# A change to a kernel

A Trainium2 kernel in Tile. Each change is traced through the code before it is run; then its result is given, and at the end why.

## The inputs

From the reference program:

~~~python
D_MODEL = 1024
BATCH = 1
SEQ = 1024
DEPTH = 1
HEAD_DIM = 64
A_HEADS = 8
A_Q_RANK = 256
A_V_LATENT = 128
IDX_HEADS = 8
IDX_DIM = 64
B_HEADS = 8
D_FF = 2816
MAX_TOPK = 256
Q_BLOCK = 128
ROPE_THETA = 10000.0
EPS = 1e-6
A_WIDTH = A_HEADS * HEAD_DIM
B_WIDTH = B_HEADS * HEAD_DIM
IN_SPLITS = (A_Q_RANK, HEAD_DIM, A_V_LATENT, IDX_DIM, IDX_HEADS,
             B_WIDTH, B_WIDTH, B_WIDTH, D_MODEL, D_MODEL)
IN_COLS = sum(IN_SPLITS)
kernel_name = 'hybrid_dsa_stickbreak_macaron'
_drawn_inputs = setup_inputs
def setup_inputs(seed: int = 0) -> dict:
    key = jax.random.key(seed)
    ks = jax.random.split(key, 24)
    f32 = jnp.float32
    def w(k, shape, fan_in):
        return jax.random.normal(k, shape, f32) * (fan_in ** -0.5)
    def gain(k, shape):
        return 1.0 + 0.02 * jax.random.normal(k, shape, f32)
    L = DEPTH
    return {
        'x': jax.random.normal(ks[0], (BATCH, SEQ, D_MODEL), f32),
        'positions': jnp.broadcast_to(jnp.arange(SEQ, dtype=jnp.int32), (BATCH, SEQ)),
        'g_ffn1': gain(ks[1], (L, D_MODEL)),
        'w1_gate': w(ks[2], (L, D_MODEL, D_FF), D_MODEL),
        'w1_up': w(ks[3], (L, D_MODEL, D_FF), D_MODEL),
        'w1_down': w(ks[4], (L, D_FF, D_MODEL), D_FF),
        'g_mix': gain(ks[5], (L, D_MODEL)),
        'w_in': w(ks[6], (L, D_MODEL, IN_COLS), D_MODEL),
        'g_cq': gain(ks[7], (L, A_Q_RANK)),
        'w_uq_a': w(ks[8], (L, A_Q_RANK, A_WIDTH), A_Q_RANK),
        'w_q_idx': w(ks[9], (L, A_Q_RANK, IDX_HEADS * IDX_DIM), A_Q_RANK),
        'g_q_a': gain(ks[10], (L, HEAD_DIM)),
        'g_k_a': gain(ks[11], (L, HEAD_DIM)),
        'w_uv_a': w(ks[12], (L, A_HEADS, A_V_LATENT, HEAD_DIM), A_V_LATENT),
        'w_o_a': w(ks[13], (L, A_WIDTH, D_MODEL), A_WIDTH),
        'w_o_b': w(ks[14], (L, B_WIDTH, D_MODEL), B_WIDTH),
        'w_out': w(ks[15], (L, D_MODEL, D_MODEL), D_MODEL),
        'g_ffn2': gain(ks[16], (L, D_MODEL)),
        'w2_gate': w(ks[17], (L, D_MODEL, D_FF), D_MODEL),
        'w2_up': w(ks[18], (L, D_MODEL, D_FF), D_MODEL),
        'w2_down': w(ks[19], (L, D_FF, D_MODEL), D_FF),
    }
def setup_inputs(seed=0):
    import zlib
    import numpy as np
    out = dict(_drawn_inputs(seed))
    spreads = {}
    factors = {'g_ffn1': 5.455, 'g_mix': 5.095, 'g_cq': 8.0, 'g_q_a': 8.0, 'g_k_a': 8.0, 'g_ffn2': 7.616}
    for name, (base, spread) in spreads.items():
        noise = np.random.default_rng([zlib.crc32(name.encode()), seed]).standard_normal(out[name].shape)
        drawn = base * np.exp(spread * noise) if base else spread * noise
        out[name] = __import__('jax').numpy.asarray(drawn.astype(out[name].dtype))
    for name, factor in factors.items():
        out[name] = (out[name] * factor).astype(out[name].dtype)
    return out
~~~

## The kernel

This version passes the check below. Parts that the changes do not touch are left out, as marked.

~~~python
from contextlib import ExitStack
from collections import defaultdict
from math import prod
import concourse.bass as bass
import concourse.tile as tile
from concourse import mybir
from concourse._compat import with_exitstack
from concourse.masks import make_identity
F32 = mybir.dt.float32
F32R = mybir.dt.float32r
# ... lines 11 to 16 stand in the diff
PSUM = bass.MemoryType.PSUM
DRAM = bass.MemoryType.DRAM
P = 128
S = 1024
D = 1024
NT = S // P
ND = D // P
# ... lines 24 to 36 left out
def _pieces(value, quantum_bits):
    out, rest = [], value
    for q in quantum_bits:
        c = round(rest * 2.0 ** q) / 2.0 ** q
        out.append(c)
        rest -= c
    out.append(rest)
    return out
def f32(ap):
    return ap.bitcast(F32)
def bc(ap, axis, n):
    a = ap.unsqueeze(axis)
    shape = list(a.shape)
    shape[axis] = n
    return a.to_broadcast(shape)
class Ring:
    def __init__(self, pool, tag, bufs, shape=(P, 512), dt=F32):
        self.pool, self.tag, self.bufs, self.shape, self.dt, self.live = pool, tag, bufs, list(shape), dt, []
# ... lines 55 to 88 stand in the diff
            if isinstance(n, str):
# ... lines 90 to 116 stand in the diff
def trunk(ctx, tc, x, positions, g_ffn1, w1_gate, w1_up, w1_down, g_mix, w_in, g_cq, w_uq_a, w_q_idx,
          g_q_a, g_k_a, w_uv_a, w_o_a, w_o_b, w_out, g_ffn2, w2_gate, w2_up, w2_down, inv_freq, out):
    nc = tc.nc
    cst = ctx.enter_context(tc.tile_pool(name="cst", bufs=1))
    small = ctx.enter_context(tc.tile_pool(name="small", bufs=4))
    dram = ctx.enter_context(tc.tile_pool(name="dram", bufs=1, space=DRAM))
    outer = ctx.enter_context(tc.tile_pool(name="outer", bufs=1))
    def rawt(name, shape=(P, 1024), dt=F32):
        return outer.tile(list(shape), dt, tag="raw", name=name, bufs=2)
    def wt(name):
        return outer.tile([P, 1024], F32R, tag="w", name=name, bufs=4)
    def ht(name, dt=F32R):
        return outer.tile([P, 1024], dt, tag="h", name=name, bufs=16)
# ... lines 130 to 139 left out
    gcol1 = column(g_ffn1, ND, "gcol1")
    gcolm = column(g_mix, ND, "gcolm")
    gcol2 = column(g_ffn2, ND, "gcol2")
    gcolq = column(g_cq, QR // P, "gcolq")
    def rsqrt(ss, n, dim):
        ms = sm("ms", n)
        nc.vector.tensor_scalar(ms, ss, 1.0 / dim, EPS, op0=ALU.mult, op1=ALU.add)
# ... lines 147 to 149 left out
    def split(src, nm, view=None, rawt=rawt, wt=wt):
        raw = rawt(nm + "r")
        rv, n = (raw, 1024) if view is None else view(raw)
        nc.sync.dma_start(rv, src)
        wh = wt(nm + "h")
        nc.scalar.activation(wh[:, 0:n], raw[:, 0:n], AF.Copy)
        wl = wt(nm + "l")
        nc.gpsimd.tensor_tensor(wl[:, 0:n], raw[:, 0:n], f32(wh[:, 0:n]), op=ALU.subtract)
        return wh, wl
# ... lines 159 to 166 left out
    def norm_t(xs, gcol, psum, pool, nm):
        hi = [ht(f"{nm}hi{k}") for k in range(ND)]
        lo = [ht(f"{nm}lo{k}") for k in range(ND)]
# ... lines 170 to 190 left out
        def s(name, dt=F32):
            return pool.tile([P, 1024], dt, tag="s", name=nm + name)
# ... lines 193 to 252 left out
    qkd = {nm: dram.tile([512, S], F32, name=f"{nm}d") for nm in ("qh", "ql", "kh", "kl")}
# ... lines 254 to 257 left out
    vad = [dram.tile([P, S], F32, name=f"va{p}d") for p in "hl"]
# ... lines 259 to 261 left out
    with tc.tile_pool(name="s1", bufs=25) as pool, tc.tile_pool(name="ps1", bufs=2, space=PSUM) as psum:
        xs = []
        for t in range(NT):
            xt = pool.tile([P, 1024], F32, tag="s", name=f"x{t}")
            nc.sync.dma_start(xt, x[0, t * P:(t + 1) * P, :])
            xs.append(xt)
        hi, lo = norm_t(xs, gcol1, psum, pool, "a")
        ffn(xs, hi, lo, w1_gate, w1_up, w1_down, psum, pool, "a")
# ... lines 270 to 280 left out
    fp = tc.tile_pool(name="sf", bufs=1)
    fps = tc.tile_pool(name="psf", bufs=2, space=PSUM)
# ... lines 283 to 288 stand in the diff
        def wqk(pr, base):
            return wcols(w_in, base + pr * P, P, 0, ND, f"wqk{base}{pr}")
        def proj_v(n):
            W = [wcols(w_in, C_VB + n * 256, 256, 4 * j, 4, f"wvb{n}{j}") for j in range(2)]
            for t in range(NT):
                m = slice(t * P, (t + 1) * P)
                yield W[0][1], W[1][1], fbank
                ps = fbank("psvb")[:, 0:256]
# ... lines 297 to 303 stand in the diff
                p3 = ps.rearrange("p (h d) -> p h d", h=4)
                nc.scalar.activation(e4[:, :, 0, :], p3, AF.Copy)
                nc.vector.tensor_sub(e4[:, :, 1, :], p3, f32(e4[:, :, 0, :]))
                nc.sync.dma_start(vd[m, n * 512:n * 512 + 512], f32(ev))
            weave.mark(f"v{n}", vd)
        def fproj(W, half):
            wh, wl = W
            cols = slice(half * 512, half * 512 + 512)
            ps = fbank("psf")
# ... lines 313 to 319 stand in the diff
            yield from proj_v(0)
            todo = [(pr, w) for pr in range(4) for w in ((C_QB, "qh", "ql", HD ** -0.5), (C_KB, "kh", "kl", 1.0))]
            nxt = wqk(todo[0][0], todo[0][1][0])
            for n, (pr, (base, nh_, nl_, sc)) in enumerate(todo):
                W, nxt = nxt, wqk(todo[n + 1][0], todo[n + 1][1][0]) if n + 1 < len(todo) and n != 3 else None
                for half in range(2):
                    yield W[1], fbank
                    ps, cols = yield from fproj(W, half)
                    th, tl_ = evr("evh"), evr("evl")
                    nc.scalar.activation(th, ps, AF.Copy, scale=sc)
                    nc.vector.scalar_tensor_tensor(tl_, ps, sc, f32(th), op0=ALU.mult, op1=ALU.subtract)
                    nc.sync.dma_start(qkd[nh_][pr * P:(pr + 1) * P, cols], f32(th))
                    nc.sync.dma_start(qkd[nl_][pr * P:(pr + 1) * P, cols], f32(tl_))
                if n % 2:
                    weave.mark(f"qk{pr}", qkd["kl"], qkd["kh"], qkd["qh"], qkd["ql"])
                if n == 3:
                    yield from proj_v(1)
                    nxt = wqk(todo[4][0], todo[4][1][0])
            wg = lambda g: wcols(w_in, C_GA + g * P, P, 0, ND, f"wg{g}")
            nxt = wg(0)
# ... lines 340 to 345 stand in the diff
                    ps, cols = yield from fproj(W, half)
                    ev = f32(evr("evg"))
                    nc.scalar.activation(ev, ps, AF.Copy if g >= 2 * ND - LEFT else AF.Sigmoid)
                    nc.sync.dma_start(gd[g * P:(g + 1) * P, cols], ev)
        def topk(group, gi):
            n = len(group)
            def tl(name, dt=F32):
                return cst.tile([P, n], dt, name=f"{name}{gi}")
            cnt, sig, kth, thr = tl("cnt"), tl("sig"), tl("kth"), tl("thr")
# ... lines 355 to 366 stand in the diff
            for b, i in enumerate(group):
                nk = (i + 1) * P
                a, d = (2 * TOPK - 1.0 - nk) / 2, (nk + 1.0) / 2
                c = slice(b, b + 1)
# ... lines 371 to 402 stand in the diff
            nc.vector.tensor_scalar(lo16, lo16, 1, None, op0=ALU.add)
            nc.vector.tensor_scalar(m, lo16, 16, None, op0=ALU.logical_shift_right)
            nc.vector.tensor_tensor(hi16, hi16, m, op=ALU.add)
            nc.vector.tensor_scalar(lo16, lo16, 0xFFFF, None, op0=ALU.bitwise_and)
            nc.vector.scalar_tensor_tensor(cand, hi16, 16, lo16, op0=ALU.logical_shift_left, op1=ALU.bitwise_or)
            Tf, cf = T.bitcast(F32), cand.bitcast(F32)
            count(ALU.is_ge, cf)
            fix = tl("fix")
            nc.vector.tensor_tensor(fix, cnt, kth, op=ALU.is_ge)
            nc.vector.tensor_tensor(cf, cf, Tf, op=ALU.subtract)
            nc.vector.tensor_tensor(cf, cf, fix, op=ALU.mult)
            nc.vector.tensor_tensor(Tf, Tf, cf, op=ALU.add)
            nc.vector.tensor_mul(Tf, Tf, sig)
            flip()
            rem = tl("rem")
# ... lines 418 to 425 stand in the diff
                nc.vector.tensor_scalar(rem[:, c], cnt[:, c], -1.0, float(TOPK), op0=ALU.mult, op1=ALU.add)
# ... lines 427 to 433 stand in the diff
        late = {}
        more = [topk(groups[0], 0), topk(groups[1], 1), fillers()]
        with tc.tile_pool(name="s2", bufs=1) as pool, tc.tile_pool(name="ps2", bufs=2, space=PSUM) as psum:
            def s(name, tag="s", bufs=2, dt=F32, shape=(P, 1024)):
                return pool.tile(list(shape), dt, tag=tag, name=name, bufs=bufs)
            bank, pbank, dbank = Ring(psum, "q", 2), Ring(psum, "p", 2), Ring(psum, "dot", 2)
            NW = 264
            mw = dict(rawt=lambda name: s(name, "rawM", 1, shape=(P, 4 * NW)),
# ... lines 442 to 449 left out
            posi = cst.tile([P, NT], I32, name="posi")
# ... lines 451 to 460 left out
            ang, n_, nh, nl = (tmp[:, j * 256:(j + 1) * 256] for j in range(4))
# ... lines 462 to 464 left out
            nc.vector.tensor_scalar(n_, ang, 1.0 / TWO_PI, MAG, op0=ALU.mult, op1=ALU.add)
            nc.vector.tensor_scalar(n_, n_, -MAG, None, op0=ALU.add)
            nc.vector.tensor_scalar(nh, n_, 1.0 / 2048, MAG, op0=ALU.mult, op1=ALU.add)
            nc.vector.tensor_scalar(nh, nh, -MAG, 2048.0, op0=ALU.add, op1=ALU.mult)
            nc.vector.tensor_sub(nl, n_, nh)
            for c in _pieces(TWO_PI, (10, 23, 36)):
                for part in (nh, nl):
                    nc.vector.scalar_tensor_tensor(ang, part, -c, ang, op0=ALU.mult, op1=ALU.add)
# ... lines 473 to 496 left out
            def latents():
                for half in range(2):
                    cqn = s(f"cqn{half}", "s")
                    for q in range(4):
                        t = 4 * half + q
                        m = slice(t * P, (t + 1) * P)
                        yield Wcq[0][1], Wcq[1][1], bank
                        ps = bank("pscq")
                        for k in range(ND):
                            wh, wl = (w[:, (k % 4) * QR:(k % 4 + 1) * QR] for w in Wcq[k // 4])
                            mm3(ps[:, 0:QR], h2h[k][:, m], h2l[k][:, m], wh, wl, k == 0, k == ND - 1)
                        c = cqn[:, q * QR:(q + 1) * QR]
                        ss = sm("ss")
                        nc.scalar.activation(c, ps[:, 0:QR], AF.Square, accum_out=ss)
                        rs = rsqrt(ss, 1, QR)
                        nc.vector.tensor_scalar(c, ps[:, 0:QR], rs, None, op0=ALU.mult)
                    cols = slice(half * 512, half * 512 + 512)
                    for j in range(2):
                        yield cqn, pbank
                        ps = pbank("pscqt")
                        for q in range(4):
                            nc.tensor.transpose(ps[:, q * P:(q + 1) * P], cqn[:, q * QR + j * P:q * QR + (j + 1) * P], ident)
                        nc.scalar.activation(cqh[j][:, cols], ps, AF.Copy, scale=gcolq[:, j:j + 1])
                        nc.vector.scalar_tensor_tensor(cql[j][:, cols], ps, gcolq[:, j:j + 1], f32(cqh[j][:, cols]),
                                                       op0=ALU.mult, op1=ALU.subtract)
                    weave.mark(f"cq{half}", cql[0], cql[1])
            def keys():
# ... lines 524 to 527 left out
                for t in range(NT):
# ... lines 529 to 535 left out
                    va = s("va", "va", 2, F32R, (P, 2 * P))
# ... lines 537 to 542 left out
                for a, nm in ((1, "i"), (0, "a")):
# ... lines 544 to 553 left out
                    p1 = t1[:, 0:512].rearrange("p (t d) -> p t d", t=NT)
                    p2 = t1[:, 512:1024].rearrange("p (t d) -> p t d", t=NT)
                    nc.vector.tensor_mul(p1, KK4[:, :, a, :], cos2)
                    nc.vector.tensor_mul(p2.rearrange("p t (s d) -> p t s d", s=2),
# ... lines 558 to 560 left out
                    nc.vector.tensor_add(kd.rearrange("p (t a d) -> p t a d", t=NT, a=2), bc(p1, 2, 2), bc(p2, 2, 2))
                    if a:
                        kh, kl = (s(f"ki{p}", "ki", 2, F32R) for p in "hl")
                    for half in range(2):
# ... lines 565 to 569 left out
                        cols = slice(half * 512, half * 512 + 512)
# ... lines 571 to 580 left out
                    if a:
                        KX["h"], KX["l"] = kh, kl
                        weave.mark("kidx", kh, kl)
            def qstack(W, t, ct, st, norm, nm):
                m = slice(t * P, (t + 1) * P)
                yield W[1], f"cq{t // 4}", bank
                ps = bank("psq")
# ... lines 588 to 594 stand in the diff
                    nc.scalar.activation(p1, ps, AF.Square)
                    ss = sm("ss8", H)
                    nc.vector.tensor_reduce(ss, v(p1), axis=AX.X, op=ALU.add)
                    rs = rsqrt(ss, H, HD)
                nc.vector.tensor_mul(v(p1), v(ps), bc(ct[:, t, :], 1, H))
                nc.vector.tensor_mul(v4(p2), v4(ps)[:, :, ::-1, :],
                                     bc(st[:, t, :].rearrange("p (s d) -> p s d", s=2), 1, H))
# ... lines 602 to 608 stand in the diff
                    nc.tensor.transpose(ps[:, j * P:(j + 1) * P], p1[:, j * P:(j + 1) * P], ident)
                Q4 = QS.rearrange("p (j e t) -> p j e t", j=4, e=2)
                ps4 = ps.rearrange("p (j t) -> p j t", j=4)
                for e in range(2):
                    z, y = slice(e * HD, (e + 1) * HD), slice((1 - e) * HD, (2 - e) * HD)
                    nc.scalar.activation(Q4[z, :, e], ps4[z], AF.Copy)
                    nc.vector.tensor_sub(Q4[y, :, e], ps4[z], f32(Q4[z, :, e]))
                return QS
            QI = {}
            def index_queries():
                yield "ka"
                W = wcols(w_q_idx, 0, 512, 0, 2, "wqi", **mw)
                for n, i in enumerate(order):
                    if n > 1:
                        yield f"score{order[n - 2]}"
                    QI[i] = yield from qstack(W, i, cos2, sin2, False, "qsi")
                    weave.mark(f"qi{i}", QI[i])
                weave.mark("wqi")
            def indexer():
                for n, i in enumerate(order):
                    yield "kidx", f"qi{i}"
                    nk = (i + 1) * P
                    acc = spool.tile([P, nk], F32, name=f"u{i}")
                    for h in range(H):
                        for c0 in range(0, nk, 512):
                            w = min(512, nk - c0)
                            yield dbank
                            ps = dbank("psdot")
                            lh = QI[i][:, h * P:(h + 1) * P]
                            x = max(w, 256)
                            nc.tensor.matmul(ps[:, 0:x], lh, KX["h"][:, c0:c0 + x], start=True, stop=False)
                            nc.tensor.matmul(ps[:, 0:x], lh, KX["l"][:, c0:c0 + x], start=False, stop=True)
                            r = s("relu", "relu", 3, shape=(P, 512))[:, 0:w]
                            nc.scalar.activation(r, ps[:, 0:w], AF.Relu)
                            wv, ac = WI[:, i, h:h + 1], acc[:, c0:c0 + w]
                            if h == 0:
                                nc.vector.tensor_scalar(ac, r, wv, None, op0=ALU.mult)
                            else:
                                nc.vector.scalar_tensor_tensor(ac, r, wv, ac, op0=ALU.mult, op1=ALU.add)
                    nc.gpsimd.affine_select(acc[:, i * P:nk], acc[:, i * P:nk], pattern=[[-1, P]], compare_op=ALU.is_ge,
                                            fill=LOW, base=0, channel_multiplier=1)
                    score[i] = acc
                    weave.mark(f"score{i}", acc)
            def queries():
                yield "wqi"
                W = wcols(w_uq_a, 0, 512, 0, 2, "wuq", **mw)
                for t in range(NT):
                    QS = yield from qstack(W, t, qcos, qsin, True, "qsa")
                    nc.sync.dma_start(qad[t * P:(t + 1) * P, :], f32(QS))
            print("A0", dict(weave.free)); weave.run([latents(), keys(), indexer(), index_queries(), queries()], more)
# ... lines 659 to 668 stand in the diff
            nc.vector.tensor_copy(eye, ident)
            nc.gpsimd.affine_select(hidden, hidden, pattern=[[-1, P]], compare_op=ALU.is_gt, fill=NEG, base=0,
                                    channel_multiplier=1)
            work = [(h, c) for h in range(H) for c in (1, 0)]
            A = {}
            def sticks():
                n = 0
                for h, c in work:
                    r = slice(h * HD, (h + 1) * HD)
                    if c:
                        yield f"qk{h // 2}"
                        qs, kh, kl = (s(nm, nm, 2, F32R) for nm in ("qs", "kkh", "kkl"))
                        for a, nm in enumerate("hl"):
                            z = slice(a * HD, (a + 1) * HD)
                            nc.sync.dma_start(f32(qs[z, :]), qkd["q" + nm][r, :])
                            nc.sync.dma_start(f32(kh[z, :]), qkd["kh"][r, :])
# ... lines 685 to 693 stand in the diff
                            yield qs, kh, kl, zbank
                            zp = zbank("psz")
                            lq = qs[:, i * P:(i + 1) * P]
                            nc.tensor.matmul(zp[:, 0:x], lq, kh[:, c0:c0 + x], start=True, stop=False)
                            if c0 + w == nk:
                                nc.tensor.matmul(zp[:, w - P:w], eye, hidden, start=False, stop=False,
                                                 skip_group_check=True)
                            nc.tensor.matmul(zp[:, 0:x], lq, kl[:, c0:c0 + x], start=False, stop=True)
                            nc.scalar.activation(left[:, c0:c0 + w], zp[:, 0:w], AF.Sigmoid, scale=-1.0)
                            nc.scalar.activation(a[:, c0:c0 + w], zp[:, 0:w], AF.Sigmoid)
                        back = left[:, 0:nk][:, ::-1]
                        nc.vector.tensor_tensor_scan(back, back, back, 1.0, op0=ALU.mult, op1=ALU.bypass)
                        nc.vector.tensor_mul(a[:, 0:nk - 1], a[:, 0:nk - 1], left[:, 1:nk])
                        A[n] = a
                        weave.mark(f"s{n}", a)
                        n += 1
            def values():
                n = 0
                for h, c in work:
# ... lines 713 to 720 left out
                    def product(j, off, pt):
                        kc = slice(j * P, (j + 1) * P)
# ... lines 723 to 726 left out
                    for j in range(4 * c + 4):
# ... lines 728 to 733 left out
                        if j >= 4 * c:
                            weave.mark(f"a{n + lo_}")
# ... lines 736 to 744 left out
                    yt = s("yt", "yt", 1, shape=(P, 512))[0:HD]
                    nc.scalar.activation(yt, yp[HD:P, :], AF.Copy)
                    nc.vector.tensor_add(yt, yp[0:HD, :], yt)
                    nc.sync.dma_start(ybd[h * HD:(h + 1) * HD, c * 512:c * 512 + 512], yt)
                    n += 4
            weave.mark("stick")
            def until(name):
                yield name
            print("B0", dict(weave.free)); weave.run([values(), sticks(), *more[:2], until("tail")], more[2:])
        scoped.close()
        ybh = [ht(f"ybh{p}") for p in range(4)]
        ybl = [ht(f"ybl{p}") for p in range(4)]
        yah = [ht(f"yah{p}") for p in range(4)]
        yal = [ht(f"yal{p}") for p in range(4)]
        with tc.tile_pool(name="s4", bufs=1) as pool, tc.tile_pool(name="ps4", bufs=2, space=PSUM) as psum:
            def s(name, tag="s", bufs=6, dt=F32, shape=(P, 1024)):
# ... lines 761 to 766 stand in the diff
            for t, d in ((kah, kad[0]), (kal, kad[1]), (vah, vad[0]), (val, vad[1])):
                nc.sync.dma_start(f32(t), d)
# ... lines 769 to 775 left out
            nc.gpsimd.tensor_tensor(uvl, raw, f32(uvh), op=ALU.subtract)
            E, OT = {}, {}
            def logits():
                n = 0
                for i in range(NT):
                    nk = (i + 1) * P
                    bias = s("bias", "bias", 2, BF16)
                    if i >= 2:
                        nc.sync.dma_start(bias[:, 0:nk], bd[:, boff[i]:boff[i] + nk])
                    else:
                        zero = s("zero", "zero", 1, BF16, (P, 256))
                        nc.vector.memset(zero[:, 0:nk], 0.0)
                        nc.gpsimd.affine_select(bias[:, 0:nk], zero[:, 0:nk], pattern=[[-1, nk]], compare_op=ALU.is_ge,
                                                fill=NEG, base=i * P, channel_multiplier=1)
                    QS = s("qsa", "qs", 2, F32R)
                    nc.sync.dma_start(f32(QS), qad[i * P:(i + 1) * P, :])
                    for h in range(H):
# ... lines 793 to 796 left out
                        for g, c0 in enumerate(range(0, nk, 512)):
                            yield QS, kal, lbank
                            lp = lbank("psL")
                            n_ = min(512, nk - c0)
                            w = max(n_, 256)
# ... lines 802 to 817 left out
            def latent_values():
# ... lines 819 to 857 left out
            def head_values():
                for i in range(1, NT, 2):
                    yield f"o{i}"
                    cols = slice((i - 1) * P, (i + 1) * P)
                    for pr in range(4):
                        yield fbank
                        yp = fbank("psya")[:, 0:256]
                        for e in range(2):
                            h = 2 * pr + e
                            oh, ol = (a[:, (h % 4) * 256:(h % 4 + 1) * 256] for a in OT[i // 2, h // 4])
                            hc = slice(h * P, (h + 1) * P)
                            mm3(yp, uvh[:, hc], uvl[:, hc], oh, ol, e == 0, e == 1)
                        nc.scalar.activation(yah[pr][:, cols], yp, AF.Copy)
                        nc.vector.tensor_sub(yal[pr][:, cols], yp, f32(yah[pr][:, cols]))
                    weave.mark(f"ya{i}")
            def other_output():
                for p in range(4):
                    yr = s("ybr", "ybr", 1)
                    nc.sync.dma_start(yr, ybd[p * P:(p + 1) * P, :])
                    nc.scalar.activation(ybh[p], yr, AF.Copy)
                    nc.gpsimd.tensor_tensor(ybl[p], yr, f32(ybh[p]), op=ALU.subtract)
                wob = lambda d: wcols(w_o_b, d * P, 2 * P, 0, 4, f"wob{d}")
                nxt = wob(0)
                for d in range(0, ND, 2):
                    W, nxt = nxt, wob(d + 2) if d + 2 < ND else None
                    wh, wl = W
                    for e in range(2):
                        for half in range(2):
                            yield wl, ybl[3], fbank
                            cols = slice(half * 512, half * 512 + 512)
                            ps = fbank("psob")
                            for k in range(4):
                                c = slice((2 * k + e) * P, (2 * k + e + 1) * P)
                                mm3(ps, wh[:, c], wl[:, c], ybh[k][:, cols], ybl[k][:, cols], k == 0, k == 3)
                                if k < 3:
                                    yield
                            ob = f32(evr("ob"))
                            nc.scalar.activation(ob, ps, AF.Copy)
                            nc.sync.dma_start(obd[(d + e) * P:(d + e + 1) * P, cols], ob)
            print("C0", dict(weave.free)); weave.run([head_values(), latent_values(), logits()] + more[2:] + [other_output()], [])
    print("C1", dict(weave.free)); print({k:round(v) for k,v in weave.marks.items()})
    with tc.tile_pool(name="s6", bufs=25) as pool, tc.tile_pool(name="ps6", bufs=2, space=PSUM) as psum:
        xs = []
        for t in range(NT):
            xt = pool.tile([P, 1024], F32, tag="s", name=f"x2{t}")
            nc.sync.dma_start(xt, xd[t * P:(t + 1) * P, :])
            xs.append(xt)
        MH, ML = [], []
        for d in range(0, ND, 2):
            wh, wl = wcols(w_o_a, d * P, 2 * P, 0, 4, f"woa{d}")
            for e in range(2):
                ga, gb, ob = (ht(n, F32) for n in ("ga", "gb", "ob2"))
                r = slice((d + e) * P, (d + e + 1) * P)
# ... lines 911 to 913 left out
                if d + e >= ND - LEFT:
                    nc.scalar.activation(gb, gb, AF.Sigmoid)
                nc.gpsimd.tensor_tensor(gb, gb, ob, op=ALU.mult)
                ps = psum.tile([P, 1024], F32, tag="gu", name="psm", bufs=3)
                for half in range(2):
                    cols = slice(half * 512, half * 512 + 512)
                    for k in range(4):
                        c = slice((2 * k + e) * P, (2 * k + e + 1) * P)
# ... lines 922 to 928 left out
                MH.append(mh)
                ML.append(ml)
        for n in range(4):
            W = [wcols(w_out, n * 256, 256, 4 * j, 4, f"wout{n}{j}") for j in range(2)]
            c = slice(n * 256, n * 256 + 256)
            for t in range(NT):
                m = slice(t * P, (t + 1) * P)
                ps = psum.tile([P, 512], F32, tag="d", name="psout", bufs=2)[:, 0:256]
# ... lines 937 to 940 left out
        hi, lo = norm_t(xs, gcol2, psum, pool, "b")
# ... lines 942 to 947 left out
def kernel(**inputs):
# ... lines 949 to 957 left out
    for name, a in feed.items():
        arrays[f"in_{name}_dram"] = a
        args.append(nc.dram_tensor(f"in_{name}_dram", a.shape, _mybir.dt.from_np(a.dtype), kind="ExternalInput").ap())
    for i, (shape, dtype) in enumerate(_OUTS):
        dt = _mybir.dt.from_np(_np.dtype(dtype))
        args.append(nc.dram_tensor(f"out_{i}_dram", shape, dt, kind="ExternalOutput").ap())
# ... lines 964 to 968 left out
~~~

## The check

Each version is built for the chip and then run in the instruction-level simulator with its race detector on. The run must end, and the outputs must be finite and agree with the reference within bounds. A version can fail by a data race, a semaphore race, a deadlock, NaN or inf, wrong values, a read of memory that it has not written, or a refusal by the build. The simulator fills memory that was never written with NaN and refuses most reads of bytes that still belong to an earlier tile. Tile gives a tile its slot at its first write; tiles of one tag take their slots in the order in which the code first writes them, while other ready work may be reordered; a deadlock over slots is found when the kernel is built.

## Change 1, to the kernel above

~~~diff
--- before.py
+++ after.py
@@ -11,6 +11,7 @@
 I32 = mybir.dt.int32
 BF16 = mybir.dt.bfloat16
 F16 = mybir.dt.float16
+U16 = mybir.dt.uint16
 AF = mybir.ActivationFunctionType
 ALU = mybir.AluOpType
 AX = mybir.AxisListType
@@ -55,34 +56,62 @@
     def __call__(self, name):
         self.live = (self.live + [self.pool.tile(self.shape, self.dt, tag=self.tag, name=name, bufs=self.bufs)])[-self.bufs:]
         return self.live[-1]
-HOP = 0.15
 class Weave:
-    RATE = {"PE": 2400.0, "DVE": 960.0, "Activation": 1200.0, "Pool": 450.0}
+    HOP = 0.15
+    COST = {"PE": (0.0, 2400.0), "DVE": (0.07, 960.0), "Activation": (0.1, 1200.0), "Pool": (0.15, 460.0)}
     def __init__(self, nc):
         self.nc, self.seen = nc, len(nc.cur_bb.bb.instructions)
-        self.free, self.at, self.by, self.marks, self.need = defaultdict(float), defaultdict(float), {}, {}, {}
+        self.free, self.at, self.by = defaultdict(float), defaultdict(float), {}
+        self.marks, self.need = {}, {}
+        self.gaps = defaultdict(lambda: [(0.0, float("inf"))])
+    def cost(self, eng, outs, ins):
+        fixed, rate = self.COST[eng]
+        n = max([a.free_size() for a in outs[:1] + ins], default=1)
+        if eng == "PE":
+            n = max(outs[0].free_size(), 256)
+        else:
+            fixed += 0.08 * (len(outs) > 1)
+        if eng == "DVE":
+            wide = [a for a in outs[:1] + ins if a.free_size() > 1]
+            if any(a.space == PSUM for a in wide):
+                fixed += 0.06
+            elif len(wide) <= 2:
+                n *= (0.5 if any(a.dtype in (F32, F32R, I32) for a in wide) else 0.25) * len(outs)
+        return fixed + n / rate
+    def place(self, eng, t, cost):
+        gaps = self.gaps[eng]
+        for n, (a, z) in enumerate(gaps):
+            a, s = max(a, t), a
+            if a + cost <= z:
+                gaps[n:n + 1] = ([(s, a)] if a - s > 0.1 and eng != "PE" else []) + [(a + cost, z)]
+                del gaps[:-16]
+                self.free[eng] = max(self.free[eng], a + cost)
+                return a + cost
     def flush(self):
         traced = self.nc.cur_bb.bb.instructions
-        for ins in traced[self.seen:]:
-            eng = str(ins.engine).split(".")[-1]
-            outs = [a.bass_ap.tensor.name for a in ins.outs if hasattr(a, "bass_ap")]
-            names = outs + [a.bass_ap.tensor.name for a in ins.ins if hasattr(a, "bass_ap")]
-            t = max((self.at[n] + HOP * (self.by.get(n) != eng) for n in names), default=0.0)
-            size = prod(n for _, n in list(ins.outs[0].ap)[1:]) if outs else 1
-            if eng in self.RATE:
-                t = max(t, self.free[eng])
-                t += max(size, 256) / self.RATE[eng] if eng == "PE" else 0.08 + size / self.RATE[eng]
-                self.free[eng] = t
+        for i in traced[self.seen:]:
+            eng = str(i.engine).split(".")[-1]
+            outs, ins = ([a.bass_ap for a in s if hasattr(a, "bass_ap")] for s in (i.outs, i.ins))
+            if not outs:
+                continue
+            names = {a.tensor.name for a in outs + ins}
+            t = max((self.at[n] + self.HOP * (self.by.get(n) != eng) for n in names), default=0.0)
+            if eng in self.COST:
+                t = self.place(eng, t, self.cost(eng, outs, ins))
             else:
-                self.free["DMA"] = max(self.free["DMA"], self.free["PE"]) + size * 5e-4 / 0.3
+                self.free["DMA"] = max(self.free["DMA"], self.free["PE"]) + outs[0].free_size() * P * 4e-6 / 0.3
                 t = max(t, self.free["DMA"]) + 2.0
+            written = {a.tensor.name for a in outs}
             for n in names:
-                if n in outs or t > self.at[n]:
+                if n in written or t > self.at[n]:
                     self.at[n], self.by[n] = t, eng
         self.seen = len(traced)
     def mark(self, name, *tiles):
         self.flush()
-        self.marks[name] = max([self.at[t.tensor.name] + HOP for t in tiles], default=self.free["PE"])
+        self.marks[name] = max([self.at[t.tensor.name] + self.HOP for t in tiles], default=self.free["PE"])
+    def opened(self):
+        self.flush()
+        self.free["DMA"] = max(self.free.values())
     def when(self, needs):
         t = 0.0
         for n in needs if isinstance(needs, (tuple, list)) else (needs,):
@@ -90,27 +119,25 @@
                 t = max(t, self.marks.get(n, float("inf")))
             elif isinstance(n, Ring):
                 if len(n.live) == n.bufs:
-                    t = max(t, self.at[n.live[0].tensor.name] + HOP)
+                    t = max(t, self.at[n.live[0].tensor.name] + self.HOP)
             elif n is not None:
-                t = max(t, self.at[n.tensor.name] + HOP)
+                t = max(t, self.at[n.tensor.name] + self.HOP)
         return t
     def run(self, mains, more):
-        need = self.need
         mains = list(mains)
         while mains:
             self.flush()
-            now = self.free["PE"]
             best = None
             for g in mains + more:
-                t = self.when(need.get(g))
+                t = self.when(self.need.get(g))
                 if best is None or t < best[0]:
                     best = t, g
-                if t <= now:
+                if t <= self.free["PE"]:
                     break
             t, g = best
             assert t < float("inf"), "streams wait for one another"
             try:
-                need[g] = next(g)
+                self.need[g] = next(g)
             except StopIteration:
                 (mains if g in mains else more).remove(g)
 @with_exitstack
@@ -283,6 +310,7 @@
     weave = Weave(nc)
     with fp as fpool, fps as fpsum, tc.manual_schedule(engines={nc.tensor.engine}), ExitStack() as scoped:
         spool = scoped.enter_context(tc.tile_pool(name="ss", bufs=1))
+        junks = [spool.tile([P, 1024], BF16, name=f"junk{e}") for e in "va"]
         score = {}
         fbank = Ring(fpsum, "f", 2)
         evr = Ring(fpool, "ev", 3, (P, 512), F32R)
@@ -297,7 +325,7 @@
                 for k in range(ND):
                     wh, wl = (w[:, (k % 4) * 256:(k % 4 + 1) * 256] for w in W[k // 4])
                     mm3(ps, h2h[k][:, m], h2l[k][:, m], wh, wl, k == 0, k == ND - 1)
-                    if k == 3:
+                    if k % 2 and k < ND - 1:
                         yield
                 ev = evr("evv")
                 e4 = ev.rearrange("p (h a d) -> p h a d", h=4, a=2)
@@ -313,7 +341,7 @@
             for k in range(ND):
                 c = slice(k * P, (k + 1) * P)
                 mm3(ps, wh[:, c], wl[:, c], h2h[k][:, cols], h2l[k][:, cols], k == 0, k == ND - 1)
-                if k % 2 and k < ND - 1:
+                if k < ND - 1:
                     yield
             return ps, cols
         def fillers():
@@ -340,6 +368,7 @@
             for g in range(2 * ND):
                 if g == 2 * ND - LEFT:
                     weave.mark("tail")
+                    yield "sparse"
                 W, nxt = nxt, wg(g + 1) if g + 1 < 2 * ND else None
                 for half in range(2):
                     yield W[1], fbank
@@ -355,12 +384,17 @@
             T, cand, m = tl("T", I32), tl("cand", I32), tl("m", I32)
             def count(op, th):
                 for b, i in enumerate(group):
-                    nc.vector.tensor_scalar(late["v"][:, 0:(i + 1) * P], score[i], th if th == 0.0 else th[:, b:b + 1], 0.0,
+                    nc.vector.tensor_scalar(junks[0][:, 0:(i + 1) * P], score[i], th if th == 0.0 else th[:, b:b + 1], 0.0,
                                             op0=op, op1=ALU.add, accum_out=cnt[:, b:b + 1])
             def flip():
                 for b, i in enumerate(group):
                     nc.vector.tensor_scalar(score[i], score[i], sig[:, b:b + 1], None, op0=ALU.mult)
-            yield "stick", f"hi{gi - 1}" if gi else None
+            def x2(name, nk, dt):
+                return late["pool"].tile([P, (max(group) + 1) * P], dt, tag=f"x2{gi}", name=name, bufs=3)[:, 0:nk]
+            def halves(b, i):
+                nk = (i + 1) * P
+                return score[i].bitcast(U16)[:, 0:2 * nk:2], score[i].bitcast(BF16)[:, 1:2 * nk:2]
+            yield [f"score{i}" for i in group]
             count(ALU.is_ge, 0.0)
             nc.vector.tensor_scalar(sig, cnt, float(TOPK), 2.0, op0=ALU.is_ge, op1=ALU.mult)
             nc.vector.tensor_scalar(sig, sig, -1.0, None, op0=ALU.add)
@@ -371,32 +405,46 @@
                 nc.vector.tensor_scalar(kth[:, c], sig[:, c], a, d, op0=ALU.mult, op1=ALU.add)
                 nc.vector.tensor_scalar(thr[:, c], kth[:, c], 2.0, -float(nk), op0=ALU.mult, op1=ALU.add)
             flip()
-            hi = []
-            for b, i in enumerate(group):
-                nk = (i + 1) * P
-                hi.append(late["pool"].tile([P, 1024], BF16, tag="x2", name="hi", bufs=3)[:, 0:nk])
-                nc.vector.tensor_copy(hi[b], score[i].bitcast(BF16)[:, 1:2 * nk:2])
+            def by_sign(bits):
+                nc.vector.tensor_scalar(T, T, -2147483648, None, op0=ALU.bitwise_or)
+                for bit in bits:
+                    nc.vector.tensor_scalar(cand, T, 1 << bit, None, op0=ALU.bitwise_or)
+                    for b, i in enumerate(group):
+                        nc.scalar.activation(junks[1][:, 0:(i + 1) * P], score[i], AF.Sign,
+                                             bias=cand.bitcast(F32)[:, b:b + 1], accum_out=cnt[:, b:b + 1])
+                    yield cnt
+                    nc.vector.tensor_tensor(m, cnt, thr, op=ALU.is_ge)
+                    nc.vector.scalar_tensor_tensor(T, m, bit, T, op0=ALU.logical_shift_left, op1=ALU.bitwise_or)
+                nc.vector.tensor_scalar(T, T, 0x7FFFFFFF, None, op0=ALU.bitwise_and)
+            def by_count(words, th):
+                for b, i in enumerate(group):
+                    nc.vector.tensor_scalar(junks[0][:, 0:(i + 1) * P], words[b], th[:, b:b + 1], 0.0,
+                                            op0=ALU.is_ge, op1=ALU.add, accum_out=cnt[:, b:b + 1])
             nc.vector.memset(T, 0)
-            for bit in range(30, 15, -1):
-                nc.vector.tensor_scalar(cand, T, 1 << bit, None, op0=ALU.bitwise_or)
+            yield from by_sign(range(30, 15, -1))
+            if gi:
+                yield from by_sign(range(15, -1, -1))
+                yield "stick"
+            else:
+                yield "stick"
+                words = [x2("word", (i + 1) * P, U16) for i in group]
+                above, low, clow = tl("above"), tl("low"), tl("clow")
                 for b, i in enumerate(group):
-                    nc.vector.tensor_scalar(late["v"][:, 0:(i + 1) * P], hi[b], cand.bitcast(F32)[:, b:b + 1], 0.0,
-                                            op0=ALU.is_ge, op1=ALU.add, accum_out=cnt[:, b:b + 1])
-                yield cnt
-                nc.vector.tensor_tensor(m, cnt, kth, op=ALU.is_ge)
-                nc.vector.scalar_tensor_tensor(T, m, bit, T, op0=ALU.logical_shift_left, op1=ALU.bitwise_or)
-            weave.mark(f"hi{gi}")
-            nc.vector.tensor_scalar(T, T, -2147483648, None, op0=ALU.bitwise_or)
-            for bit in range(15, -1, -1):
-                nc.vector.tensor_scalar(cand, T, 1 << bit, None, op0=ALU.bitwise_or)
-                for b, i in enumerate(group):
-                    nc.scalar.activation(late["a"][:, 0:(i + 1) * P], score[i], AF.Sign, bias=cand.bitcast(F32)[:, b:b + 1],
-                                         accum_out=cnt[:, b:b + 1])
-                yield cnt
-                nc.vector.tensor_tensor(m, cnt, thr, op=ALU.is_ge)
-                nc.vector.scalar_tensor_tensor(T, m, bit, T, op0=ALU.logical_shift_left, op1=ALU.bitwise_or)
-            yield "hi1"
-            nc.vector.tensor_scalar(T, T, 0x7FFFFFFF, None, op0=ALU.bitwise_and)
+                    c = slice(b, b + 1)
+                    lo, up = halves(b, i)
+                    nc.vector.scalar_tensor_tensor(words[b], up, T.bitcast(F32)[:, c], lo, op0=ALU.is_equal, op1=ALU.mult)
+                    nc.vector.tensor_scalar(junks[0][:, 0:(i + 1) * P], up, T.bitcast(F32)[:, c], 0.0,
+                                            op0=ALU.is_gt, op1=ALU.add, accum_out=above[:, c])
+                nc.vector.tensor_tensor(above, kth, above, op=ALU.subtract)
+                nc.vector.memset(low, 0.0)
+                for bit in range(15, -1, -1):
+                    nc.vector.tensor_scalar(clow, low, float(1 << bit), None, op0=ALU.add)
+                    by_count(words, clow)
+                    yield cnt
+                    nc.vector.tensor_tensor(m, cnt, above, op=ALU.is_ge)
+                    nc.vector.scalar_tensor_tensor(low, m, float(1 << bit), low, op0=ALU.mult, op1=ALU.add)
+                nc.vector.tensor_copy(m, low)
+                nc.vector.tensor_tensor(T, T, m, op=ALU.bitwise_or)
             lo16, hi16 = tl("lo16", I32), tl("hi16", I32)
             nc.vector.tensor_scalar(lo16, T, 0xFFFF, None, op0=ALU.bitwise_and)
             nc.vector.tensor_scalar(hi16, T, 16, None, op0=ALU.logical_shift_right)
@@ -418,8 +466,7 @@
             for b, i in enumerate(group):
                 yield Tf
                 nk = (i + 1) * P
-                eq, cum = (late["pool"].tile([P, 1024], F16, tag="x2", name=n_, bufs=3)[:, 0:nk] for n_ in ("eq", "cum"))
-                gt = score[i]
+                eq, cum, gt = (x2(n_, nk, F16) for n_ in ("eq", "cum", "gt"))
                 c = slice(b, b + 1)
                 nc.vector.tensor_scalar(eq, score[i], Tf[:, c], None, op0=ALU.is_equal)
                 nc.vector.tensor_scalar(gt, score[i], Tf[:, c], 0.0, op0=ALU.is_gt, op1=ALU.add, accum_out=cnt[:, c])
@@ -427,7 +474,7 @@
                 nc.vector.tensor_tensor_scan(cum, eq, eq, 0.0, op0=ALU.add, op1=ALU.bypass)
                 nc.vector.scalar_tensor_tensor(eq, cum, rem[:, c], eq, op0=ALU.is_le, op1=ALU.mult)
                 nc.vector.tensor_add(gt, gt, eq)
-                bias = late["pool"].tile([P, 1024], BF16, tag="x2", name="biasw", bufs=3)[:, 0:nk]
+                bias = cum.bitcast(BF16)
                 nc.vector.tensor_scalar(bias, gt, -NEG, NEG, op0=ALU.mult, op1=ALU.add)
                 nc.sync.dma_start(bd[:, boff[i]:boff[i] + nk], bias)
         LEFT = 4
@@ -588,7 +635,8 @@
                 for j in range(2):
                     c = slice(j * 512, j * 512 + 512)
                     mm3(ps, cqh[j][:, m], cql[j][:, m], W[0][:, c], W[1][:, c], j == 0, j == 1)
-                p1, p2 = s("qx", "qx", 2, shape=(P, 512)), s("qy", "qy", 1, shape=(P, 512))
+                QS = s(nm, "qs", 2, F32R)
+                p1, p2 = s("qx", "qx", 2, shape=(P, 512)), f32(QS[:, 0:512])
                 v = lambda a: a.rearrange("p (h d) -> p h d", h=H)
                 v4 = lambda a: a.rearrange("p (h s d) -> p h s d", h=H, s=2)
                 if norm:
@@ -602,7 +650,6 @@
                 nc.gpsimd.tensor_tensor(p1, p1, p2, op=ALU.add)
                 if norm:
                     nc.vector.tensor_mul(v(p1), v(p1), bc(rs, 2, HD))
-                QS = s(nm, "qs", 2, F32R)
                 yield p1, pbank
                 ps = pbank("psqt")
                 for j in range(4):
@@ -659,10 +706,11 @@
         with tc.tile_pool(name="s3", bufs=1) as pool, tc.tile_pool(name="ps3", bufs=2, space=PSUM) as psum:
             def s(name, tag="s", bufs=6, dt=F32, shape=(P, 1024)):
                 return pool.tile(list(shape), dt, tag=tag, name=name, bufs=bufs)
-            late.update(pool=pool, v=s("junkv", "jv", 1, BF16), a=s("junka", "ja", 1, BF16))
+            weave.opened()
+            late["pool"] = pool
             zbank, tbank, ybank = Ring(psum, "z", 3), Ring(psum, "t", 2), Ring(psum, "y", 1)
             pring = Ring(pool, "pt", 3, (P, 1024), F32R)
-            NA = 6
+            NA, rows = (4, 4), ([], [])
             tri = s("tri", "tri", 1, BF16, (P, 2 * P))
             nc.vector.memset(tri, 0.0)
             eye, hidden = tri[:, 0:P], tri[:, P:2 * P]
@@ -685,9 +733,12 @@
                             nc.sync.dma_start(f32(kl[z, :]), qkd["kl"][r, :])
                     for i in range(4 * c, 4 * c + 4):
                         nk = (i + 1) * P
-                        if n >= NA:
-                            yield f"a{n - NA}"
-                        a, left = s("sa", "a", NA), s("left", "left", 2)
+                        old = rows[c][-NA[c]:]
+                        if len(old) == NA[c]:
+                            yield f"a{old[0]}"
+                        rows[c].append(n)
+                        a = s("sa", f"a{c}", NA[c], shape=(P, 512 * (c + 1)))
+                        left = s("left", "left", 2)
                         for c0 in range(0, nk, 512):
                             w = min(512, nk - c0)
                             x = max(w, 256)
@@ -761,6 +812,8 @@
                 return pool.tile(list(shape), dt, tag=tag, name=name, bufs=bufs)
             tc.keep_in_program_order(nc.scalar.preload_act_table_set("exp_and_others"))
             NE = 8
+            weave.opened()
+            weave.mark("sparse")
             lbank, obank, tbank = Ring(psum, "L", 3), Ring(psum, "o", 1), Ring(psum, "pT", 2)
             pring = Ring(pool, "pt", 3, (P, 1024), F32R)
             kah, kal, vah, val = (s(n, n, 1, F32R) for n in ("kah", "kal", "vah", "val"))
~~~

### Trace

1. Hunks in order.
 - Adds `U16`.
 - Weave: new cost model and gap placement; `opened()` lifts the modelled DMA time. This decides the order in which streams are traced.
 - `junks`: two BF16 [P,1024] tiles in `spool`, replacing tags `jv` and `ja`.
 - `proj_v` and `fproj` yield more often.
 - `fillers`: `yield "sparse"` at g = 2*ND-LEFT = 12.
 - `topk`: starts on its scores, uses Sign counts for high bits, 16-bit words for group 0; tags `x20`, `x21`.
 - `bias` becomes a bitcast of `cum`; `gt` is its own F16 tile.
 - `qstack`: `p2` lies in `QS`, and tag `qy` goes.
 - s3: `a0`, `a1` with 4 slots each, replacing `a` with 6.
 - s4: `opened()` and `mark("sparse")`.

2. Is the Sign search on high bits sound? With g above, e equal and l below, the sum is 2g+e-nk, against thr = 2*kth-nk. A tie at a candidate counts half, so it can matter only where a score equals a candidate with clear low bits. Candidates are never 0, so the exact zeros that ReLU makes do not meet one. The later `fix` step against `cand` = T+1 stands. No fault found.

3. Are the low words right? `by_sign` has run only over bits 30 to 16 of a zeroed T and ends with `& 0x7FFFFFFF`, so `T.bitcast(F32)` has zero low bits and equals its BF16 upper half exactly. `words[b]` is (up == T)*lo, at most 65535, exact in fp32. `above` becomes kth minus the count above. `low` is memset before the first `clow`; bits 15 to 0 add up to at most 65535; `tensor_copy(m, low)` gives an integer and the OR joins it to T. Mixed operand dtypes convert to fp32 on VectorE, and all operands are SBUF.

4. Tag `x2{gi}`: the old code kept one `hi` per row in 3 slots, so a group holds at most 3 rows. Three words fill the slots and are last read by `by_count`; then `eq`, `gt`, `cum` take them per row. `bias = cum.bitcast(BF16)` is written after the last read of `cum` by the `is_le` instruction, a tracked dependency. `gt` and `eq` are 0 or 1, exact in F16. This closes.

5. Stick rows: for c=1, n = 0..3 and the next c=1 rows are 8..11; `rows[1][-4:]` gives old[0]=0, so row 8 waits for `a0`. For c=0, n = 4..7, then 12 waits for `a4`. Widths 512*(c+1) cover nk of 512 and 1024. Bytes: 4*4 KiB + 4*2 KiB = 24 KiB, as 6*4 KiB. The x2 growth depends on the unprinted groups, and the total cannot be formed.

6. `qstack`: `QS` now gets its slot before the transposes. In `index_queries`, `yield f"score{order[n - 2]}"` puts the old reader first. In `queries`, t=0 waits for the score of the second-last index tile, and only `yield "wqi"` stands in front. The `wuq` load, modelled at about 7.5 us, and the norm chain make room, and `indexer` stands ahead in the list. Possible trouble, not shown; `order` is not printed.

7. `yield "sparse"`: can mains starve? `until("tail")` needs `mark("tail")`, which comes before the yield, and fillers stay in `more`. No assertion in B0. In C0, `weave.mark("sparse")` precedes `run`.

8. What does holding there move? At g=12, `W, nxt = nxt, wg(g + 1)` comes after the yield. So the load of W13 is traced in C0, where before it directly followed the `tail` mark. Tag `w` has `bufs=4`; each weight takes `wh` and `wl`, so two weights fit. At C0 entry W12 is resident.

9. First trips in C0, from T = PE time. `head_values`, `latent_values` and `logits` run to their first waits, then fillers trace W13. Modelled DMA per [P,1024] F32 is 1024*128*4e-6/0.3 = 1.75 us. `opened()` sets DMA at or above T; `kah`, `kal`, `vah`, `val` take 7.0; the `uv` raw at most 1.75 (its lines are left out); `QS` 1.75; then W13 ends near T+12. Adding 2.0, the ScalarE copy (0.95), the Pool subtract (0.15+1024/460 = 2.38) and hops gives readiness near T+18.

10. g=12 itself: two halves of 8 steps of `mm3`; at three matmuls of 512/2400 = 0.213 us each, 0.64 a step, 10.2 us in all. So near T+10 fillers wait for W13. `logits` waits for `QS`, near T+12. `other_output` has no need recorded, so `when(None)` is 0 and it is chosen.

11. Its first `next` traces four `ybr`/`ybh`/`ybl`, then `wob(0)` and, in the first loop trip, `wob(2)`, and only then yields. First writes of tag `w` now run: W12, W13, wob0, wob2, then W14, traced when fillers start g=13. Slots: wob0 takes W12's pair, wob2 takes W13's pair, and W14 needs wob0's pair, free only after all `other_output` matmuls of d=0.

12. Can those matmuls run first? They read `ybh`, made by `ht`, tag `h`, `bufs=16`. `norm_t` takes 8 `hi` plus 8 `lo` of that tag; the line that binds `h2h`/`h2l` is left out, but `norm_t` is the printed maker of such pairs. `fproj` reads all 16 until g=15. Then `ybh` waits for g=15, g=14 waits for W14, W14 for wob0's release, and that for `ybh`: a cycle.

13. Does it need the `h` tie? Even without it, TensorE keeps trace order (`manual_schedule`), and fillers stand before `other_output` in the list. wob0 needs about 10 us of PE to be traced out, while W14 is modelled ready a few microseconds after it. Any g=14 matmul traced before wob0's last one gives the same knot.

14. Was this closed before? Without the hold, W13 was loaded in B0; g=13 followed g=12 at once, W14 was traced 10 us ahead, and fillers could run on without letting `other_output` in early.

15. Forecast: values and new operands look sound. The later W13 load is expected to let `other_output` take the `w` slots that fillers' last weights need, while it needs the `h` slots that fillers hold. That gives a deadlock over slots, found at build. Remaining doubt lies in modelled times and unprinted lines, with step 6 as a second, lesser deadlock risk.

Verdict before the run: it deadlocks (chance of passing: 30 in 100).

### Result

The version deadlocked.

~~~text
DeadlockException: Deadlock detected!
Tile ybr_10476 (needed by I-10477, InstDMACopy from kernel.py::929) is waiting for a slot of tag 'ybr' (without tag= or offset=, a tile's tag is its name) of pool 's4' (bufs=1); all of that tag's slots are held by ybr_10472.
Tile bias_11098 (needed by I-11099, InstDMACopy from kernel.py::837) is waiting for a slot of tag 'bias' (without tag= or offset=, a tile's tag is its name) of pool 's4' (bufs=2); all of that tag's slots are held by bias_10645, bias_10864.
Tile qsa_11100 (needed by I-11101, InstDMACopy from kernel.py::844) is waiting for a slot of tag 'qs' of pool 's4' (bufs=2); all of that tag's slots are held by qsa_10651, qsa_10866.
Tile ybh0_10381 (needed by I-10474, InstActivation from kernel.py::930) is waiting for a slot of tag 'h' of pool 'outer' (bufs=16); all of that tag's slots are held by mhi0_4424, mhi1_4425, mhi2_4426, mhi3_4427, mhi4_4428, mhi5_4429, mhi6_4430, mhi7_4431, mlo0_4432, mlo1_4433, mlo2_4434, mlo3_4435, mlo4_4436, mlo5_4437, mlo6_4438, mlo7_4439.
Tile wg14h_10530 (needed by I-10531, InstActivation from kernel.py::182) is waiting for a slot of tag 'w' of pool 'outer' (bufs=4); all of that tag's slots are held by wob0h_10490, wob0l_10492, wob2h_10496, wob2l_10498.
Tile wob4r_11725 (needed by I-11726, InstDMACopy from kernel.py::180) is waiting for a slot of tag 'raw' of pool 'outer' (bufs=2); all of that tag's slots are held by wg14r_10528, wg15r_10718.
If the tiles on a line above must be live at the same time, raise bufs= for their tag or give some of them another tag.
  line 1017, in kernel: with _tile.TileContext(nc, schedule_with_timeline_sim=True) as tc:
~~~

## Trying a fix

Steps 11 and 12 found this cycle: `wg14h` wants tag `w` from wob0/wob2, whose matmuls need `ybh0`, which wants tag `h` from `mhi0` to `mlo7`. `head_values` writes tag `h` too. A repair can hold both streams until `fillers` is completely traced.

~~~diff
--- before.py
+++ after.py
@@ -377,4 +377,5 @@
                     nc.scalar.activation(ev, ps, AF.Copy if g >= 2 * ND - LEFT else AF.Sigmoid)
                     nc.sync.dma_start(gd[g * P:(g + 1) * P, cols], ev)
+            weave.mark("filled")
         def topk(group, gi):
             n = len(group)
@@ -910,4 +911,5 @@
                     weave.mark(f"o{i}", *OT[i // 2, 1])
             def head_values():
+                yield "filled"
                 for i in range(1, NT, 2):
                     yield f"o{i}"
@@ -925,4 +927,5 @@
                     weave.mark(f"ya{i}")
             def other_output():
+                yield "filled"
                 for p in range(4):
                     yr = s("ybr", "ybr", 1)
~~~

All of W12 to W15 now precede wob0 in tag `w`, and g=15's matmuls precede every matmul whose result or operand needs the 16 new `h` tiles, so the cycle cannot form. No tile is added. Holding `head_values` delays the `ya` marks; if left-out lines wait for them only loosely, latent tiles could run out of slots. A value fault hidden by the deadlock could also show. Both seem less likely than a pass. Chance of passing: 75 in 100.

The patched version was refused by the build.

~~~text
DOES NOT COMPILE: [INTERNAL_ERROR] [NCC_INLA001] Unhandled exception with message: === BIR verification failed ===
Reason: Instruction output is consumed by FP32r matmult I-5771 but is not rounded to FP32r
Instruction: I-5658
Opcode: TensorTensor
Instruction Source: (TensorTensor: I-5658)Source Kernel "kernel:"File "kernel.py",line 649
Output index: 0
Argument AP:
Access Pattern: [[1024,128],[1,512]]
Offset: 0
Memory Location: {qsi_5655}@SB<0,205440>(128x4096)#Internal DebugInfo: <qsi_5655||[128, 1024]>
[cut]
~~~

### A second try, on top of the first

The slot deadlock is gone, and a second fault that it hid now shows in the build. The message names `qsi_5655`, a tile of 1024 columns: a TensorTensor writes its first 512 columns unrounded, and FP32r matmult I-5771 reads that tile. In `qstack` the change set `p2 = f32(QS[:, 0:512])`, so `tensor_mul(v4(p2), ...)` writes fp32 into the tile that `indexer` passes as `lh`. The later rounding copies overwrite it, but the verifier still refuses that write. Rounding `p2` would cost index precision. The repair needs an fp32 scratch that no FP32r matmul reads. Bringing back `qy` would add 2 KiB per partition near the top of SBUF; tag `relu` already has three [P,512] fp32 slots, read only by VectorE. No other printed line of the change has this slip.

~~~diff
--- before.py
+++ after.py
@@ -638,5 +638,5 @@
                     mm3(ps, cqh[j][:, m], cql[j][:, m], W[0][:, c], W[1][:, c], j == 0, j == 1)
                 QS = s(nm, "qs", 2, F32R)
-                p1, p2 = s("qx", "qx", 2, shape=(P, 512)), f32(QS[:, 0:512])
+                p1, p2 = s("qx", "qx", 2, shape=(P, 512)), s("qy", "relu", 3, shape=(P, 512))
                 v = lambda a: a.rearrange("p (h d) -> p h d", h=H)
                 v4 = lambda a: a.rearrange("p (h s d) -> p h s d", h=H, s=2)
~~~

`QS` now receives only the rounded ScalarE copies and VectorE differences, and `p2` stays full fp32. Tag `relu` keeps three slots, so space does not grow. No yield stands between the first write of `p2` and the GpSimd add that frees it, and both rest on matmuls earlier in TensorE order, so `indexer` should not lock with it. A shifted trace order, a further build refusal or wrong values remain possible. Chance of passing: 77 in 100.

The patched version passed the check.

The pass confirms both repairs together: the build orders the kernel, the verifier accepts it and the values agree, though it was not run on a chip. The patch cures both faults and gives up tracing `other_output` and `head_values` beside the last filler blocks. The message shows the cycle for `other_output` alone, and the gate on `head_values` was not tested alone. By the printed code that gate closes a second way in: two `psya` tiles of `Ring(fpsum, "f", 2)`, traced before g=15 and with copies that wait for tag `h`, would leave `fproj` no bank for g=15.

## Why change 1 failed

A parked stream loses its place in a tag's first-write order, and a later stream may take those slots while it needs what the parked one holds. Before the change nothing parked `fillers`: W13 was traced directly after the `tail` mark, and only modelled times protected the weights behind it.

The second rule comes from the verifier: a compute result that is written unrounded into a tile that an FP32r matmul reads is refused, even if later writes replace it. The DMA with which `sticks` loads `qs` through an `f32` view from the DRAM tiles `qkd` is not refused, though its matmuls read `qs`. The separate tag `qy` had kept `p2` clear of this.

On a chip. The build stops while the instructions are being ordered, so no program exists and nothing reaches a chip.

The trace in hindsight. Steps 8, 11 and 12 decided the deadlock.

Step 10 is false: "near T+10 fillers wait for W13 ... it is chosen". Ending g=12 runs `W, nxt = nxt, wg(g + 1)` for g=13 before `yield W[1], fbank`, so W14 would have been traced first. The ids put wob0 and wob2 before W14, so `other_output` entered before g=12 ended. Likely that was the half-1 yield, where `at` plus `HOP` exceeds PE time; the body of `mm3` is left out. Step 9's T+18 therefore decides nothing, and step 15's "later W13 load" is not what let `other_output` in: what mattered is that W14 was still to be traced.

Step 14's "W14 was traced 10 us ahead" was a guess, not run. Step 15's "new operands look sound" is false: step 1 lists "`p2` lies in `QS`", and the build refused that write. Step 6's doubt is not in the deadlock message, which names no `s2` tile; in the patched version `QS` is again first written after the transposes.

To carry over. When a yield is added that parks a prefetching stream, list which tiles it still has to first-write after the park, and check whether another stream can take the same tag's slots before it while waiting on slots held by tiles that the parked stream still reads. When scratch data moves into another tile, check which instructions read that tile and what they ask of each write to it.
